# A change to a kernel

A Trainium2 kernel in raw Bass. Each change is traced through the code before it is run; then its result is given, and at the end why.

## The inputs

From the reference program:

~~~python
D_MODEL = 1024
BATCH = 1
SEQ = 256
DEPTH = 1
DEC_BATCH = 1
DEC_SEQ = 1024
PAST_LEN = 128
D_MIX = D_MODEL
CONV_W = D_MIX // 2
CONV_K = 3
N_HEADS = 4
V_DIM = (D_MIX // 2) // N_HEADS
QK_DIM = V_DIM // 2
QK_W = N_HEADS * QK_DIM
V_W = N_HEADS * V_DIM
N_GATES = 4
CHUNK = 128
N_EXPERTS = 16
EXPERT_FF = 1024
CAPACITY_FACTOR = 2
EPS = 1e-6
SPLITS = (CONV_W, 2 * CONV_W, 3 * CONV_W,
          3 * CONV_W + QK_W, 3 * CONV_W + 2 * QK_W,
          3 * CONV_W + 2 * QK_W + V_W, 3 * CONV_W + 2 * QK_W + 2 * V_W)
D_IN = 3 * CONV_W + 2 * QK_W + 2 * V_W + N_GATES * N_HEADS
kernel_name = "hybrid_conv_mlstm_ec_moe_encoder"
_drawn_inputs = setup_inputs
def setup_inputs(seed: int = 0) -> dict:
    key = jax.random.key(seed)
    ks = jax.random.split(key, 16)
    f32 = jnp.float32
    x_prompt = jax.random.normal(ks[0], (BATCH, SEQ, D_MODEL), f32)
    x_sample = jax.random.normal(ks[1], (DEC_BATCH, DEC_SEQ, D_MODEL), f32)
    norm1_g = 1.0 + 0.05 * jax.random.normal(ks[2], (DEPTH, D_MODEL), f32)
    w_in = jax.random.normal(ks[3], (DEPTH, D_MODEL, D_IN), f32) * D_MODEL ** -0.5
    conv_w = jax.random.normal(ks[4], (DEPTH, CONV_K, CONV_W), f32) * CONV_K ** -0.5
    i_bias = 0.1 * jax.random.normal(ks[5], (DEPTH, 2, N_HEADS), f32)
    f_bias = jnp.linspace(3.0, 6.0, N_HEADS, dtype=f32)[None, None, :] + \
        0.1 * jax.random.normal(ks[6], (DEPTH, 2, N_HEADS), f32)
    gate_bias = jnp.stack([i_bias[:, 0], f_bias[:, 0], i_bias[:, 1], f_bias[:, 1]], axis=1)
    head_norm_g = 1.0 + 0.05 * jax.random.normal(ks[7], (DEPTH, V_W), f32)
    w_out = jax.random.normal(ks[8], (DEPTH, D_MIX, D_MODEL), f32) * D_MIX ** -0.5
    norm2_g = 1.0 + 0.05 * jax.random.normal(ks[9], (DEPTH, D_MODEL), f32)
    w_router = jax.random.normal(ks[10], (DEPTH, D_MODEL, N_EXPERTS), f32) * D_MODEL ** -0.5
    w_gate = jax.random.normal(ks[11], (DEPTH, N_EXPERTS, D_MODEL, EXPERT_FF), f32) * D_MODEL ** -0.5
    w_up = jax.random.normal(ks[12], (DEPTH, N_EXPERTS, D_MODEL, EXPERT_FF), f32) * D_MODEL ** -0.5
    w_down = jax.random.normal(ks[13], (DEPTH, N_EXPERTS, EXPERT_FF, D_MODEL), f32) * EXPERT_FF ** -0.5
    final_g = 1.0 + 0.05 * jax.random.normal(ks[14], (D_MODEL,), f32)
    return {"x_prompt": x_prompt, "x_sample": x_sample, "norm1_g": norm1_g, "w_in": w_in,
            "conv_w": conv_w, "gate_bias": gate_bias, "head_norm_g": head_norm_g, "w_out": w_out,
            "norm2_g": norm2_g, "w_router": w_router, "w_gate": w_gate, "w_up": w_up,
            "w_down": w_down, "final_g": final_g}
def setup_inputs(seed=0):
    import zlib
    import numpy as np
    out = dict(_drawn_inputs(seed))
    spreads = {}
    factors = {'head_norm_g': 2.889, 'norm2_g': 3.206}
    for name, (base, spread) in spreads.items():
        noise = np.random.default_rng([zlib.crc32(name.encode()), seed]).standard_normal(out[name].shape)
        drawn = base * np.exp(spread * noise) if base else spread * noise
        out[name] = __import__('jax').numpy.asarray(drawn.astype(out[name].dtype))
    for name, factor in factors.items():
        out[name] = (out[name] * factor).astype(out[name].dtype)
    return out
~~~

## The kernel

This version passes the check below. Parts that the changes do not touch are left out, as marked.

~~~python
from contextlib import ExitStack
import concourse.bass as bass
from concourse import mybir
ALU = mybir.AluOpType
ACT = mybir.ActivationFunctionType
AX_X = mybir.AxisListType.X
F32 = mybir.dt.float32
F32R = mybir.dt.float32r
BF16 = mybir.dt.bfloat16
U32 = mybir.dt.uint32
P = 128
NEG = -1.0e30
# ... lines 13 to 19 left out
def hybrid_conv_mlstm_moe(nc, x_prompt, x_sample, norm1_g, w_in, conv_w, gate_bias, head_norm_g, w_out,
                          norm2_g, w_router, w_gate, w_up, w_down, final_g, y_prompt, y_sample):
    D = x_prompt.shape[2]
    SP_, SS_ = x_prompt.shape[1], x_sample.shape[1]
    T = SP_ + SS_
    KD = D // P
    NT = T // P
    NTP = SP_ // P
    CW = conv_w.shape[2]
    H = gate_bias.shape[2]
    DV = (D // 2) // H
    DK = DV // 2
    QK = H * DK
    VW = H * DV
    NE = w_gate.shape[1]
# ... lines 35 to 41 left out
    GATE_ROWS = 100
    ROWS = 36
# ... lines 44 to 48 left out
    qk_d = nc.dram_tensor("qk_d", (4, P, T), F32).ap()
    v_d = nc.dram_tensor("v_d", (T, VW), F32).ap()
    o_d = nc.dram_tensor("o_d", (T, VW), F32).ap()
# ... lines 52 to 58 left out
    groups = [(0, SP_)] + [(SP_ + i * 512, 512) for i in range(SS_ // 512)]
    BATCHES = [(0, 2), (2, 6), (6, NT)]
# ... lines 61 to 63 left out
    c_gates = c_o + VW
    CH = 256
    chunks = [("k", c_k, 0), ("q", c_q, 0)] + [("v", c_v + i * CH, i) for i in range(VW // CH)] + \
             [("o", c_o + i * CH, i) for i in range(VW // CH)]
# ... lines 68 to 78 stand in the diff
    for g in pgroups:
        if g[1] in EV_DVE:
            n_dve += 1
            ev_at.append(("dve", n_dve))
        else:
            n_act += 1
            ev_at.append(("act", n_act))
    NST = 4
    staged = [i for i, g in enumerate(pgroups) if g[1] in ("k", "q", "v", "o", "gb")]
    stage_no = {i: s for s, i in enumerate(staged)}
# ... lines 89 to 94 stand in the diff
        def sem(name):
            return out.enter_context(nc.semaphore(name))
        def keep(name, shape, dt=F32):
            return out.enter_context(nc.sbuf_tensor(name, shape, dt))
        psum = out.enter_context(nc.psum_tensor("psum", [P, 8, 512], F32))
        ident = keep("ident", [P, P])
        colS = keep("colS", [P, 36, 40])
# ... lines 102 to 118 stand in the diff
                for n, shape, dt in specs:
                    got[n] = s.enter_context(nc.sbuf_tensor(n, shape, dt))
                for part in inner:
                    with ExitStack() as t:
                        for n, shape, dt in part:
                            got[n] = t.enter_context(nc.sbuf_tensor(n, shape, dt))
            return got
        b = stage_buffers([
            ("hn_hi", [P, KD, T], F32R), ("hn_lo", [P, KD, T], F32R),
# ... lines 128 to 141 stand in the diff
            ("kTs", [P, 2, 2, P], F32), ("qz", [P, 2, H, P], F32), ("vs", [P, 2, H, VPAD], F32),
            ("og", [P, 2, VW], F32), ("negm", [P, 2, 2 * H, P], F32), ("inter", [P, 2, 4, P], F32),
            ("sts", [P, 2, 2, 2, VPAD], F32), ("cvs", [P, 2, CW // P, P], F32),
            ("X", [P, 2 * H, P], F32), ("E", [P, 2 * H, P], F32), ("SD", [P, 2 * H, P], F32),
            ("qs", [P, 2 * H, P], F32), ("hb", [P, H, DV], F32), ("ht", [P, H, DV], F32), ("junkh", [P, H, DV], F32),
            ("mix", [P, H, DV], F32), ("mxh", [P, 2, KD, P], F32R), ("mxl", [P, 2, KD, P], F32R),
# ... lines 148 to 151 left out
        RAW, RING = 8, 6
        PIECE = KD * CH
        f = stage_buffers([
            ("eraw", [P, RAW, PIECE], F32), ("ehi", [P, RING, PIECE], F32R), ("elo", [P, RING, PIECE], BF16),
            ("xg", [P, D], F32), ("xgp", [P, CH], F32),
            ("xc", [P, 2, KD, 2, NC], F32R), ("xb", [P, 2, KD, NC], BF16),
            ("gu", [P, 2, 2, 2, NC], F32), ("sg", [P, 2, NC], F32), ("hid", [P, KF, NC], F32),
            ("hc", [P, KF, 2, CAPS], F32R), ("hbf", [P, KF, CAPS], BF16),
            ("yt", [P, D], F32), ("yp", [P, CH], F32),
            ("idx", [P, 2, 2], U32), ("gcol", [P, 2], F32)])
        z = stage_buffers([("fx", [P, NT, D], F32), ("fq", [P, D], F32), ("gf", [P, D], F32),
# ... lines 163 to 169 stand in the diff
            "ld0 ld1 ld_mix0 ld_mix1 ld_x0 ld_x1 padded masked qs_done s_ps x_done e_done sd_done num_ps "
            "den_done hb_done ht_done hsum og_done mix_done mixT_ps mxh_done mxl_done o_ps x1_done "
# ... lines 172 to 176 left out
        x_in = (S["x_in0"], S["x_in1"], S["x_in2"])
        w_ind, stg = (S["w_in0"], S["w_in1"]), (S["st0"], S["st1"], S["st2"], S["st3"])
# ... lines 179 to 187 left out
        def rows_of(row):
            return row.partition_broadcast(P).rearrange("p a n -> p (a n)")
        seqs = [(0, NTP), (NTP, NT)]
# ... lines 191 to 193 left out
        def natural(ap2, lo, hi):
            return ap2[:, lo * P:hi * P]
        def reverse(ap2, lo, hi):
            return ap2[:, hi * P - 1:lo * P - 1:-1] if lo else ap2[:, hi * P - 1::-1]
# ... lines 198 to 216 left out
        def token_psum(bank, g):
            if g < 2:
                return psum[:, bank, :].rearrange("p (k t) -> p k t", k=4)
            return psum[:, bank, 0:CH].rearrange("p (c j t) -> p c j t", c=2, j=4)
# ... lines 221 to 242 stand in the diff
                    sp.wait_ge(S["rows_out"], 16 * 6)
                    for q in range(NST):
                        sp.wait_ge(stg[q], 16 * len([g for g in after_v if stage_no[g] % NST == q]))
                    with nc.allow_non_contiguous_dma(reason="decays by head"):
# ... lines 247 to 261 left out
            step_after = [5, 5] + [pgroups[g][0] + 1 for g in STATE_AT[:NT - 2]]
            for j in range(NCH + 1):
# ... lines 264 to 275 stand in the diff
                if n >= 2:
                    sp.wait_ge(S["num_ps"], n - 1)
# ... lines 278 to 303 left out
            sp.dma_start(d["hgb"][:, :], rows_of(head_norm_g)).then_inc(S["cst_in"], 16)
            sp.dma_start(d["g2b"][:, :], rows_of(norm2_g)).then_inc(S["cst_in"], 16)
# ... lines 306 to 312 left out
            sp.wait_ge(S["wo_lo"], KD)
# ... lines 314 to 345 left out
            sp.dma_start(z["gf"][:, :], rows_of(final_g.rearrange("(a d) -> a d", a=1))).then_inc(S["gf_in"], 16)
# ... lines 347 to 353 left out
        def _(pool):
            ch = Chain(pool, S["pool_ch"])
            ch(pool.memset(ident[:, :], 0.0))
            pool.affine_select(out=ident[:, :], in_=ident[:, :], compare_op=ALU.not_equal, fill=1.0, base=0,
                               pattern=[[-1, P]], channel_multiplier=1).then_inc(S["const"], 1)
            pool.memset(b["gbias"][:, :], 0.0).then_inc(S["zeroed"], 1)
# ... lines 360 to 374 stand in the diff
                who, n = ev_at[i]
                pool.wait_ge(S["ev_act"] if who == "act" else S["ev_dve"], n)
                if kind in ("k", "q"):
                    dst = qk_d[(2 if kind == "k" else 0) + m, :, t0:t0 + w]
                elif kind in ("v", "o"):
                    dst = (v_d if kind == "v" else o_d)[m * P:(m + 1) * P, part * CH:(part + 1) * CH]
# ... lines 381 to 387 stand in the diff
                        for dr in range(2):
                            rows, dst = slice(32 * dr, 32 * dr + H), slice(4 * dr, 4 * dr + 4)
                            pool.dma_start(negm_d[dst, :], b["R"][rows, 4, :]).then_inc(S["rows_out"], 16)
                            pool.dma_start(inter_d[dst, :], b["R"][rows, 3, :]).then_inc(S["rows_out"], 16)
                            last = (P - 1, 0)[dr]
                            pool.dma_start(decay_d[dst, :], b["R"][rows, 3, last::P][:, 0:NT]
                                           ).then_inc(S["rows_out"], 16)
# ... lines 395 to 405 left out
            for s in range(NST):
                pool.wait_ge(stg[s], 16 * len([i for i in staged if stage_no[i] % NST == s]))
# ... lines 408 to 495 left out
        @block.scalar
        def _(act):
# ... lines 498 to 577 stand in the diff
                        act.activation(colS[:, 12 * k:12 * k + n, 0:ROWS],
                                       psum[:, k, 0:480].rearrange("p (a c) -> p a c", c=40)[:, 0:n, 0:ROWS], ACT.Copy
                                       ).then_inc(S["col_done"], 1)
            barrier(act, 1)
            def exponentials(n):
# ... lines 583 to 585 left out
                act.activation(d["E"][:, :, :], d["X"][:, :, :], ACT.Exp).then_inc(S["e_done"], 1)
            def out_high(h):
                act.wait_ge(wo_in[h], 16)
                for k in range(4 * h, 4 * h + 4):
                    act.activation(d["woh"][:, k, :], d["woraw"][:, k, :], ACT.Copy).then_inc(S["wo_hi"], 1)
            exponentials(0)
            out_high(0)
            for n in range(NT + 2):
# ... lines 594 to 617 left out
                if n >= 2:
# ... lines 619 to 621 left out
                    act.activation(d["tkT"][:, :, :], psum[:, 1:3, :].rearrange("p a (k t) -> p (a k) t", k=4),
                                   ACT.Copy).then_inc(S["tkT_done"], 1)
# ... lines 624 to 635 left out
                if n < NT:
                    act.wait_ge(S["mixT_ps"], n + 1)
                    act.activation(d["mxh"][:, n % 2, 4:8, :], psum[:, 5, :].rearrange("p (k t) -> p k t", k=4),
                                   ACT.Copy).then_inc(S["mxh_done"], 1)
# ... lines 640 to 654 left out
            def tokens_high(e, s, g, bank):
                act.wait_ge(S["exT_ps"], 3 * e + g + 1)
                act.activation(token_slots(f["xc"][:, s, :, 0, :], g), token_psum(bank, g), ACT.Copy
                               ).then_inc(S["xc_hi"], 1)
            def y_out(e, last=False):
                act.wait_ge(S["dn_ps"], 4 * e + 4)
                act.wait_ge(S["idx_cp"], 1 + 3 * e + (2 if last else 3))
                for h in range(2):
                    act.activation(f["yt"][:, 512 * h:512 * h + 512], psum[:, 4 + h, :], ACT.Copy,
                                   scale=f["gcol"][:, 0:1])
# ... lines 665 to 715 left out
        def _(dve):
            ch = Chain(dve, S["dve_ch"])
            def inverse_root(r, v, t):
                ch(dve.tensor_scalar(v, v, EPS, None, ALU.add))
                ch(dve.tensor_scalar(r.bitcast(U32), v.bitcast(U32), -0.5, float(0x5f3759df), ALU.mult, ALU.add))
                c = 1.0
                for _ in range(3):
                    ch(dve.tensor_tensor(t, r, r, ALU.mult))
                    ch(dve.tensor_tensor(t, t, v, ALU.mult))
                    ch(dve.scalar_tensor_tensor(r, t, -3.0 * c * c, r, ALU.add, ALU.mult))
                    c = -2.0 * c ** 3
# ... lines 727 to 758 stand in the diff
                return t2[0:ROWS, :].rearrange("r (c t) -> r c t", t=P)
            def gate_rows():
                dve.wait_ge(S["zeroed"], 6)
                dve.wait_ge(S["soft"], 1)
                r = slice(64, GATE_ROWS)
                ch(dve.scalar_tensor_tensor(b["GA"][r, :], b["GA"][r, :], 0.0, b["TM"][r, :], ALU.min, ALU.subtract))
                dve.tensor_copy(b["LF"][0:H, :], b["GA"][64:64 + H, :])
                dve.tensor_copy(b["LI"][0:H, :], b["GA"][0:H, :])
                for lo, hi in seqs:
                    dve.tensor_copy(natural(b["LF"][32:32 + H, :], lo, hi), reverse(b["GA"][96:96 + H, :], lo, hi))
                    i = dve.tensor_copy(natural(b["LI"][32:32 + H, :], lo, hi),
                                        reverse(b["GA"][32:32 + H, :], lo, hi))
                ch(i)
                zero = zrow[:, 0:1].to_broadcast([ROWS, P])
                for c in range(NT):
                    t = slice(c * P, (c + 1) * P)
# ... lines 775 to 780 stand in the diff
                        ch(dve.memset(b["mst"][:, c:c + 1], 0.0))
                    else:
                        ch(dve.tensor_tensor(b["mst"][:, c:c + 1], last_col(b["MM"], c - 1),
                                             last_col(b["LF"], c - 1), ALU.add))
                    ch(dve.tensor_tensor_scan(b["MM"][:, t], b["LI"][:, t], zero, b["mst"][:, c:c + 1],
                                              ALU.max, ALU.add))
                ends = by_chunk(b["MM"])[:, :, P - 1:P].to_broadcast([ROWS, NT, P])
                dve.tensor_tensor(by_chunk(b["GA"]), by_chunk(b["LI"]), ends, ALU.subtract).then_inc(S["rows_t"], 1)
                dve.tensor_copy(b["R"][0:H, 0, :], b["LI"][0:H, :])
                dve.tensor_scalar(b["R"][0:H, 4, :], b["MM"][0:H, :], -1.0, None, ALU.mult)
                for lo, hi in seqs:
                    dve.tensor_copy(reverse(b["R"][32:32 + H, 0, :], lo, hi), natural(b["LI"][32:32 + H, :], lo, hi))
                    i = dve.tensor_scalar(reverse(b["R"][32:32 + H, 4, :], lo, hi),
                                          natural(b["MM"][32:32 + H, :], lo, hi), -1.0, None, ALU.mult)
                i.then_inc(S["rows_nat"], 1)
                dve.wait_ge(S["rows_nat"], 1)
                dve.tensor_tensor(by_chunk(b["LI"]), b["mst"][:, :].rearrange("r (c a) -> r c a", a=1)
                                  .to_broadcast([ROWS, NT, P]), by_chunk(b["MM"]), ALU.subtract
                                  ).then_inc(S["rows_t"], 1)
                dve.tensor_tensor(b["LF"][:, :], b["LF"][:, :], b["MM"][:, :], ALU.add).then_inc(S["rows_t"], 1)
# ... lines 801 to 814 left out
            def update_states(i):
                dve.wait_ge(S["u_ps"], i + 1)
                if i + 1 < NT:
                    if i >= 1:
                        dve.wait_ge(st_out[(i - 1) % 2], 32 * ((i - 1) // 2 + 1))
                    for dr, c in ((0, fwd[i]), (1, bwd[i])):
                        for pr in range(2):
# ... lines 822 to 824 left out
                            else:
                                k = dve.scalar_tensor_tensor(new, b["ST"][:, i % 2, dr, pr, 0:VA],
                                                             b["dcb"][:, dr, pr, c:c + 1],
                                                             psum[:, 1 + dr, VPAD * pr:VPAD * pr + VA],
# ... lines 829 to 844 stand in the diff
                        for col in (0, SP_ + 1, SP_ + 2, T + 3):
                            i = dve.memset(b["CU"][:, m, col:col + 1], 0.0)
                    ch(i)
                for i in of_chunk[j]:
                    if i in STATE_AT:
                        update_states(STATE_AT.index(i))
                    if i in KEYS_AT:
                        weigh_keys(KEYS_AT.index(i))
                    _, kind, part, m, t0, w = pgroups[i]
# ... lines 854 to 860 stand in the diff
                        dve.tensor_tensor(b["CU"][:, m, t0 + off:t0 + off + w], src, b["gcS"][:, m, t0:t0 + w], ALU.mult
                                          ).then_inc(S["ev_dve"], 1)
                        if i == of_chunk[j][-1]:
                            dve.wait_ge(S["ev_dve"], ev_at[i][1])
                            for mm in range(2):
                                for s0, n, o in ((0, SP_, 0), (SP_, SS_, 2)):
# ... lines 867 to 872 left out
                    else:
                        s = stage_no[i]
                        if s >= NST:
                            dve.wait_ge(stg[s % NST], 16 * (s // NST))
                        dve.tensor_tensor(b["stage"][:, s % NST, 0:w], src, b["CV"][:, m, t0:t0 + w], ALU.mult
                                          ).then_inc(S["ev_dve"], 1)
# ... lines 879 to 920 left out
            def out_low(h):
                for k in range(4 * h, 4 * h + 4):
                    dve.wait_ge(S["wo_hi"], k + 1)
                    dve.tensor_tensor(d["wol"][:, k, :], d["woraw"][:, k, :], d["woh"][:, k, :].bitcast(F32),
                                      ALU.subtract).then_inc(S["wo_lo"], 1)
# ... lines 926 to 929 left out
            for n in range(NT + 2):
# ... lines 931 to 988 left out
                if n < NT:
                    dve.wait_ge(S["mxh_done"], 2 * n + 2)
                    dve.tensor_tensor(d["mxl"][:, s, 4:8, :], psum[:, 5, :].rearrange("p (k t) -> p k t", k=4),
                                      d["mxh"][:, s, 4:8, :].bitcast(F32), ALU.subtract).then_inc(S["mxl_done"], 1)
                if 1 <= n <= NT:
# ... lines 994 to 1002 left out
                    dve.scalar_tensor_tensor(d["tk"][:, q, :], d["x1"][:, q, :], d["mt"][:, q, 1, :], d["g2b"][:, :],
                                             ALU.mult, ALU.mult).then_inc(S["tk_done"], 1)
# ... lines 1005 to 1035 left out
            dve.tensor_copy(IDX[:, :, :], by_expert(psum[:, 5, 0:2 * PROMPT])).then_inc(S["sel_done"], 1)
            dve.wait_ge(S["selT_ps"], 2)
            dve.tensor_copy(GC[:, :, :], by_expert(psum[:, 4, 0:2 * PROMPT])).then_inc(S["sel_done"], 1)
            def low(e, s, j):
                dve.wait_ge(S["ehi"], NB * e + j + 1)
                dve.tensor_tensor(f["elo"][:, j % RING, :], f["eraw"][:, raw_slot(s, j), :],
                                  f["ehi"][:, j % RING, :].bitcast(F32), ALU.subtract).then_inc(S["elo"], 1)
            def tokens_low(e, s, g, bank):
                dve.wait_ge(S["xc_hi"], 3 * e + g + 1)
                dve.tensor_tensor(token_slots(f["xc"][:, s, :, 1, :], g), token_psum(bank, g),
                                  token_slots(f["xc"][:, s, :, 0, :], g).bitcast(F32), ALU.subtract
                                  ).then_inc(S["xc_lo"], 1)
# ... lines 1048 to 1096 left out
            for n in range(NT):
# ... lines 1098 to 1101 left out
                dve.scalar_tensor_tensor(z["fx"][:, n, :], z["fx"][:, n, :], z["fs"][:, 1, n:n + 1], z["gf"][:, :],
                                         ALU.mult, ALU.mult).then_inc(S["f_y"], 1)
        @block.tensor
        def _(pe):
# ... lines 1106 to 1115 stand in the diff
                pe.wait_ge(l1[i % 2], 16 * 4 * (i // 2 + 1))
                if i == 0:
                    pe.wait_ge(S["col_done"], 3)
# ... lines 1119 to 1125 left out
            def chunk_sums(i):
# ... lines 1127 to 1129 left out
                for dr in range(2):
                    for pr in range(2):
                        for half in range(2):
                            h = 2 * pr + half
# ... lines 1134 to 1141 stand in the diff
                if i in KEYS_AT:
                    transpose_keys(KEYS_AT.index(i))
# ... lines 1144 to 1152 stand in the diff
                if i >= 4:
                    who, c = ev_at[i - 4]
                    pe.wait_ge(S["ev_act"] if who == "act" else S["ev_dve"], c)
                for k in range(KD):
                    if kind in ("v", "o"):
                        t = slice(m * P, (m + 1) * P)
# ... lines 1159 to 1180 stand in the diff
                        for q in range(3):
                            a = colslot(c, q)
                            tr = pe.transpose(psum[:, a // 12, (a % 12) * 40:(a % 12) * 40 + ROWS],
                                              b["R"][:, q, c * P:(c + 1) * P], ident[0:ROWS, 0:ROWS])
                            if a % 12 == 11 or a == 3 * NT - 1:
                                tr.then_inc(S["colT_ps"], 1)
# ... lines 1187 to 1272 left out
            pe.transpose(psum[:, 5, 0:SEL], GIF[:, :], ident[0:SEL, 0:SEL]).then_inc(S["selT_ps"], 1)
            pe.transpose(psum[:, 4, 0:SEL], GV[:, :], ident[0:SEL, 0:SEL]).then_inc(S["selT_ps"], 1)
# ... lines 1275 to 1283 left out
            def products(o, j, c, x, xb):
                hi = gate_up_tiles(f["ehi"][:, j % RING, :])
                lo = gate_up_tiles(f["elo"][:, j % RING, :])
# ... lines 1287 to 1358 left out
~~~

## The check

Each version is built for the chip and then run in the instruction-level simulator with its race detector on. The run must end, and the outputs must be finite and agree with the reference within bounds. A version can fail by a data race, a semaphore race, a deadlock, NaN or inf, wrong values, a read of memory that it has not written, or a refusal by the build. The simulator fills memory that was never written with NaN and refuses most reads of bytes that still belong to an earlier tile.

## Change 1, to the kernel above

~~~diff
--- before.py
+++ after.py
@@ -68,11 +68,14 @@
     for i in range(CW // CH):
         chunks += [("gc", c_gc + i * CH, i), ("u", c_u + i * CH, i), ("gb", c_gb + i * CH, i)]
     NCH = len(chunks)
-    pgroups = [(-1, "gate", 0, 0, t0, w) for t0, w in groups]
+    pgroups = []
+    for t0, w in groups:
+        pgroups += [(-1, "gate", 0, 0, t0, w)]
+        pgroups += [(j, chunks[j][0], 0, m, t0, w) for j in range(2) for m in range(2)]
     for j, (kind, _, part) in enumerate(chunks):
         if kind in ("v", "o"):
             pgroups += [(j, kind, part, t, 0, CH) for t in range(NT)]
-        else:
+        elif j >= 2:
             pgroups += [(j, kind, part, m, t0, w) for m in range(2) for t0, w in groups]
     EV_DVE = ("u", "gb")
     ev_at, n_act, n_dve = [], 0, 0
@@ -89,6 +92,7 @@
     of_chunk = {j: [i for i, g in enumerate(pgroups) if g[0] == j] for j in range(-1, NCH)}
     KEYS_AT = [of_chunk[5][0] + 4 * i for i in range(NT)]
     STATE_AT = [g + 3 for g in KEYS_AT]
+    EXPS_AT = [of_chunk[2][3], of_chunk[2][5], of_chunk[2][7]]
     after_v = [i for i in staged if pgroups[i][1] in ("k", "q", "v")]
     out = ExitStack()
     with out:
@@ -102,17 +106,6 @@
         zrow = keep("zrow", [ROWS, 1])
         aff = keep("aff", [P, NT, NE])
         logit_max = keep("logit_max", [P, NT, 4])
-        HALF2, PROMPT = 32, 64
-        SEL = PROMPT + NE
-        AFF = keep("AFF", [SEL, SS_ // 2])
-        GV = keep("GV", [SEL, P])
-        GI = keep("GI", [SEL, P], U32)
-        GIF = keep("GIF", [SEL, P])
-        GV2 = keep("GV2", [NE, P])
-        GI2 = keep("GI2", [NE, P])
-        from_first = keep("from_first", [NE, P])
-        GC = keep("GC", [P, NE, 2])
-        IDX = keep("IDX", [P, NE, 2], U32)
         def stage_buffers(specs, *inner):
             got = {}
             with ExitStack() as s:
@@ -128,14 +121,25 @@
             ("wraw", [P, 2, KD, CH], F32), ("whi", [P, 2, KD, CH], F32R), ("wlo", [P, 2, KD, CH], F32R),
             ("stage", [P, NST, 512], F32),
             ("graw", [P, KD, 4 * H], F32), ("gbias", [P, 1], F32), ("cw", [P, 3, CW // P], F32),
-            ("wg_hi", [P, KD, P], F32R), ("wg_lo", [P, KD, P], F32R), ("mst", [ROWS, NT], F32),
+            ("GA", [P, T], F32), ("g1c", [P, KD], F32), ("wg_hi", [P, KD, P], F32R), ("wg_lo", [P, KD, P], F32R), ("mst", [ROWS, NT], F32),
             ("st1", [P, 3, NT], F32)],
-            [("xa", [P, NT, D], F32), ("g1", [P, D], F32), ("sq1", [P, D], F32)],
-            [("R", [ROWS, 5, T], F32), ("GA", [P, T], F32), ("LI", [ROWS, T], F32), ("LF", [ROWS, T], F32),
+            [("xa", [P, NT, D], F32), ("sq1", [P, D], F32)],
+            [("R", [ROWS, 5, T], F32), ("LI", [ROWS, T], F32), ("LF", [ROWS, T], F32),
              ("MM", [ROWS, T], F32), ("TM", [P, T], F32)],
             [("gcS", [P, 2, T], F32), ("CU", [P, 2, T + 4], F32), ("CV", [P, 2, T], F32),
              ("kT1", [P, 2, 2, 2, P], F32), ("v1", [P, 2, 2, H, VPAD], F32), ("wk", [P, 2, H, DK], F32),
              ("ST", [P, 2, 2, 2, VPAD], F32), ("dcb", [P, 2, 2, NT], F32)])
+        HALF2, PROMPT = 32, 64
+        SEL = PROMPT + NE
+        AFF = keep("AFF", [SEL, SS_ // 2])
+        GV = keep("GV", [SEL, P])
+        GI = keep("GI", [SEL, P], U32)
+        GIF = keep("GIF", [SEL, P])
+        GV2 = keep("GV2", [NE, P])
+        GI2 = keep("GI2", [NE, P])
+        from_first = keep("from_first", [NE, P])
+        GC = keep("GC", [P, NE, 2])
+        IDX = keep("IDX", [P, NE, 2], U32)
         d = stage_buffers([
             ("woh", [P, KD, D], F32R), ("wol", [P, KD, D], F32R),
             ("masks", [P, 2, P], F32), ("hgb", [P, VW], F32), ("g2b", [P, D], F32), ("wr", [P, KD, NE], F32),
@@ -163,7 +167,7 @@
                            ("fs", [P, 4, NT], F32)])
         S = {n: sem("s_" + n) for n in (
             "bar act_ch dve_ch pool_ch "
-            "x_in0 x_in1 x_in2 g1_in xg_done const zeroed small_in sumsq xn_done xT_ps hn_hi hn_lo "
+            "x_in0 x_in1 x_in2 g1_in g1_small const zeroed small_in sumsq xn_done xT_ps hn_hi hn_lo "
             "w_in0 w_in1 wg_hi wg_lo w_hi w_lo proj ev_act ev_dve st0 st1 st2 st3 "
             "soft rows_t rows_exp rows_nat rows_out colT_ps "
             "cst_in dcb_in col_done wo_in0 wo_in1 wo_hi wo_lo l1_0 l1_1 kT_ps wk_done u_ps st_upd st_out0 st_out1 "
@@ -221,22 +225,33 @@
         block = out.enter_context(nc.Block())
         @block.sync
         def _(sp):
-            for i, (lo, hi) in enumerate(BATCHES):
+            def load_tokens(i):
+                lo, hi = BATCHES[i]
                 for n in range(lo, hi):
                     sp.dma_start(b["xa"][:, n, :], x_chunk[n]).then_inc(x_in[i], 16)
-                if i == 0:
-                    sp.dma_start(b["g1"][:, :], rows_of(norm1_g)).then_inc(S["g1_in"], 16)
-                if i == 1:
-                    sp.wait_ge(S["zeroed"], 1)
-                    with nc.allow_non_contiguous_dma(reason="gate columns, biases and taps"):
-                        sp.dma_start(b["graw"][:, :, :], w_in[0, :, c_gates:c_gates + 4 * H]
-                                     .rearrange("(k p) n -> p k n", p=P)).then_inc(S["small_in"], 16)
-                        for row, g in ((0, 0), (32, 2), (64, 1), (96, 3)):
-                            sp.dma_start(b["gbias"][row:row + H, 0:1], gate_bias[0, g, :]
-                                         .rearrange("(h a) -> h a", a=1)).then_inc(S["small_in"], 16)
-                        for k in range(3):
-                            sp.dma_start(b["cw"][:, k, :], conv_w[0, k, :].rearrange("(c p) -> p c", p=P)
-                                         ).then_inc(S["small_in"], 16)
+            def load_chunk(j):
+                if j >= 2:
+                    sp.wait_ge(S["w_lo"], j - 1)
+                col = chunks[j][1]
+                sp.dma_start(b["wraw"][:, j % 2, :, :], w_in[0, :, col:col + CH]
+                             .rearrange("(k p) n -> p k n", p=P)).then_inc(w_ind[j % 2], 16)
+            load_tokens(0)
+            sp.wait_ge(S["zeroed"], 1)
+            with nc.allow_non_contiguous_dma(reason="gate columns, gains, biases and taps"):
+                sp.dma_start(b["g1c"][:, :], norm1_g[0].rearrange("(k p) -> p k", p=P)).then_inc(S["g1_in"], 16)
+                sp.dma_start(b["graw"][:, :, :], w_in[0, :, c_gates:c_gates + 4 * H]
+                             .rearrange("(k p) n -> p k n", p=P)).then_inc(S["g1_in"], 16)
+            load_chunk(0)
+            load_tokens(1)
+            load_chunk(1)
+            with nc.allow_non_contiguous_dma(reason="biases and taps"):
+                for row, g in ((0, 0), (32, 2), (64, 1), (96, 3)):
+                    sp.dma_start(b["gbias"][row:row + H, 0:1], gate_bias[0, g, :]
+                                 .rearrange("(h a) -> h a", a=1)).then_inc(S["small_in"], 16)
+                for k in range(3):
+                    sp.dma_start(b["cw"][:, k, :], conv_w[0, k, :].rearrange("(c p) -> p c", p=P)
+                                 ).then_inc(S["small_in"], 16)
+            load_tokens(2)
             def load_state_step(i):
                 if i == 0:
                     sp.wait_ge(S["colT_ps"], 3)
@@ -264,12 +279,8 @@
                 for i in range(NT):
                     if step_after[i] == j - 1:
                         load_state_step(i)
-                if j < NCH:
-                    if j >= 2:
-                        sp.wait_ge(S["w_lo"], j - 1)
-                    col = chunks[j][1]
-                    sp.dma_start(b["wraw"][:, j % 2, :, :], w_in[0, :, col:col + CH]
-                                 .rearrange("(k p) n -> p k n", p=P)).then_inc(w_ind[j % 2], 16)
+                if 2 <= j < NCH:
+                    load_chunk(j)
             barrier(sp, 1)
             def load_scan(n):
                 s, t = n % 2, tokens_of(n)
@@ -360,15 +371,11 @@
             ch(pool.memset(zrow[:, :], 0.0))
             pool.memset(b["wg_hi"][:, :, :].bitcast(F32), 0.0).then_inc(S["zeroed"], 1)
             pool.memset(b["wg_lo"][:, :, :].bitcast(F32), 0.0).then_inc(S["zeroed"], 1)
-            pool.wait_ge(S["g1_in"], 16)
-            for n in range(NT):
-                pool.wait_ge(S["sumsq"], n + 1)
-                pool.tensor_tensor(b["xa"][:, n, :], b["xa"][:, n, :], b["g1"][:, :], ALU.mult
-                                   ).then_inc(S["xg_done"], 1)
-            pool.wait_ge(S["hn_lo"], NT)
-            pool.memset(b["R"][:, :, :], 0.0).then_inc(S["zeroed"], 1)
-            pool.memset(b["LF"][:, :], 0.0).then_inc(S["zeroed"], 1)
-            pool.memset(b["LI"][:, :], 0.0).then_inc(S["zeroed"], 1)
+            def clear_rows():
+                pool.wait_ge(S["hn_lo"], NT)
+                pool.memset(b["R"][:, :, :], 0.0).then_inc(S["zeroed"], 1)
+                pool.memset(b["LF"][:, :], 0.0).then_inc(S["zeroed"], 1)
+                pool.memset(b["LI"][:, :], 0.0).then_inc(S["zeroed"], 1)
             def store_group(i):
                 _, kind, part, m, t0, w = pgroups[i]
                 s = stage_no[i] % NST
@@ -381,7 +388,9 @@
                 else:
                     dst = conv_d[2 * part + m, :, t0:t0 + w]
                 pool.dma_start(dst, b["stage"][:, s, 0:w]).then_inc(stg[s], 16)
-                if i == of_chunk[1][-1]:
+                if i == of_chunk[1][2]:
+                    clear_rows()
+                if i == of_chunk[2][-1]:
                     pool.wait_ge(S["rows_nat"], 1)
                     pool.wait_ge(S["rows_exp"], 9)
                     with nc.allow_non_contiguous_dma(reason="one decay a chunk"):
@@ -498,80 +507,105 @@
             ch = Chain(act, S["act_ch"])
             def tokens_high(n):
                 act.wait_ge(S["xT_ps"], n + 1)
-                act.activation(b["hn_hi"][:, :, n * P:(n + 1) * P], psum[:, 2 * (n % 3):2 * (n % 3) + 2, :]
+                act.activation(b["hn_hi"][:, :, n * P:(n + 1) * P], psum[:, 2 * (n % 2):2 * (n % 2) + 2, :]
                                .rearrange("p a (k t) -> p (a k) t", k=4), ACT.Copy).then_inc(S["hn_hi"], 1)
-            for lo, hi in BATCHES:
-                act.wait_ge(x_in[BATCHES.index((lo, hi))], 16 * (hi - lo))
+            def token_sums(i, lo, hi):
+                act.wait_ge(x_in[i], 16 * (BATCHES[i][1] - BATCHES[i][0]))
                 for n in range(lo, hi):
                     if n >= 1:
                         act.wait_ge(S["sumsq"], n)
                     act.activation(b["sq1"][:, :], b["xa"][:, n, :], ACT.Square, scale=D ** -0.5,
                                    accum_out=b["st1"][:, 0, n:n + 1]).then_inc(S["sumsq"], 1)
-                if lo == 0:
-                    for n in range(lo, hi):
-                        tokens_high(n)
-                elif hi < NT:
-                    act.wait_ge(S["small_in"], 16 * 8)
-                    act.wait_ge(S["zeroed"], 3)
-                    for row, g in ((0, 0), (32, 2), (64, 1), (96, 3)):
-                        w = act.activation(b["wg_hi"][:, :, row:row + H], b["graw"][:, :, g * H:(g + 1) * H], ACT.Copy)
-                    w.then_inc(S["wg_hi"], 1)
-            for n in range(BATCHES[0][1], NT):
-                tokens_high(n)
             def split_high(j):
                 act.wait_ge(w_ind[j % 2], 16 * (j // 2 + 1))
                 if j >= 2:
                     act.wait_ge(S["proj"], of_chunk[j - 2][-1] + 1)
-                act.activation(b["whi"][:, j % 2, :, :], b["wraw"][:, j % 2, :, :], ACT.Copy).then_inc(S["w_hi"], 1)
+                for k in range(KD):
+                    w = act.activation(b["whi"][:, j % 2, k, :], b["wraw"][:, j % 2, k, :], ACT.Copy,
+                                       scale=b["g1c"][:, k:k + 1])
+                w.then_inc(S["w_hi"], 1)
+            def evict(i):
+                j, kind, part, m, t0, w = pgroups[i]
+                act.wait_ge(S["proj"], i + 1)
+                src = psum[:, 4 + i % 4, 0:w]
+                if kind in ("k", "q", "v", "o"):
+                    s = stage_no[i]
+                    if s >= NST:
+                        act.wait_ge(stg[s % NST], 16 * (s // NST))
+                    dst = b["stage"][:, s % NST, 0:w]
+                if kind == "gate":
+                    if i == 0:
+                        act.wait_ge(S["small_in"], 16 * 7)
+                    e = act.activation(b["GA"][0:GATE_ROWS, t0:t0 + w], psum[0:GATE_ROWS, 4 + i % 4, 0:w],
+                                       ACT.Identity, bias=b["gbias"][0:GATE_ROWS, 0:1])
+                elif kind == "q":
+                    e = act.activation(dst, src, ACT.Copy, scale=DK ** -0.5)
+                elif kind == "o":
+                    e = act.activation(dst, src, ACT.Sigmoid)
+                elif kind == "gc":
+                    if part == 0 and m == 0 and t0 == 0:
+                        act.wait_ge(S["colT_ps"], 3)
+                        act.wait_ge(S["rows_out"], 16 * 6)
+                    if part > 0:
+                        act.wait_ge(S["ev_dve"], ev_at[of_chunk[j - 2][-1]][1])
+                    e = act.activation(b["gcS"][:, m, t0:t0 + w], src, ACT.Copy)
+                else:
+                    e = act.activation(dst, src, ACT.Copy)
+                e.then_inc(S["ev_act"], 1)
+            token_sums(0, 0, 2)
+            act.wait_ge(S["zeroed"], 3)
+            act.wait_ge(S["g1_small"], 1)
+            for row, g in ((0, 0), (32, 2), (64, 1), (96, 3)):
+                w = act.activation(b["wg_hi"][:, :, row:row + H], b["graw"][:, :, g * H:(g + 1) * H], ACT.Copy)
+            w.then_inc(S["wg_hi"], 1)
             split_high(0)
-            for j in range(-1, NCH):
-                if 0 <= j < NCH - 1:
+            tokens_high(0)
+            tokens_high(1)
+            token_sums(1, 2, 6)
+            split_high(1)
+            for i in range(3):
+                evict(i)
+            tokens_high(2)
+            tokens_high(3)
+            evict(3)
+            token_sums(2, 6, 7)
+            tokens_high(4)
+            evict(4)
+            token_sums(2, 7, 8)
+            tokens_high(5)
+            token_sums(2, 8, NT)
+            evict(5)
+            evict(6)
+            tokens_high(6)
+            tokens_high(7)
+            evict(7)
+            tokens_high(8)
+            evict(8)
+            tokens_high(9)
+            for i in range(9, len(pgroups)):
+                j, kind = pgroups[i][0], pgroups[i][1]
+                if j >= 2 and i == of_chunk[j][0] and j + 1 < NCH:
                     split_high(j + 1)
-                for i in of_chunk[j]:
-                    _, kind, part, m, t0, w = pgroups[i]
-                    if kind in EV_DVE:
-                        continue
-                    act.wait_ge(S["proj"], i + 1)
-                    src = psum[:, 4 + (i + 2) % 4, 0:w]
-                    if kind in ("k", "q", "v", "o"):
-                        s = stage_no[i]
-                        if s >= NST:
-                            act.wait_ge(stg[s % NST], 16 * (s // NST))
-                        dst = b["stage"][:, s % NST, 0:w]
-                    if kind == "gate":
-                        if i == 0:
-                            act.wait_ge(S["hn_lo"], NT)
-                        e = act.activation(b["GA"][0:GATE_ROWS, t0:t0 + w], psum[0:GATE_ROWS, 4 + (i + 2) % 4, 0:w],
-                                           ACT.Identity, bias=b["gbias"][0:GATE_ROWS, 0:1])
-                    elif kind == "q":
-                        e = act.activation(dst, src, ACT.Copy, scale=DK ** -0.5)
-                    elif kind == "o":
-                        e = act.activation(dst, src, ACT.Sigmoid)
-                    elif kind == "gc":
-                        if part == 0 and m == 0 and t0 == 0:
-                            act.wait_ge(S["colT_ps"], 3)
-                            act.wait_ge(S["rows_out"], 16 * 6)
-                        if part > 0:
-                            act.wait_ge(S["ev_dve"], ev_at[of_chunk[j - 2][-1]][1])
-                        e = act.activation(b["gcS"][:, m, t0:t0 + w], src, ACT.Copy)
-                    else:
-                        e = act.activation(dst, src, ACT.Copy)
-                    e.then_inc(S["ev_act"], 1)
-                if j == -1:
-                    act.wait_ge(S["ev_act"], 3)
+                if kind not in EV_DVE:
+                    evict(i)
+                if i == of_chunk[-1][-1]:
+                    act.wait_ge(S["ev_act"], i + 1)
                     r = slice(64, GATE_ROWS)
                     ch(act.activation(b["TM"][r, :], b["GA"][r, :], ACT.Abs))
                     ch(act.activation(b["TM"][r, :], b["TM"][r, :], ACT.Exp, scale=-1.0))
                     act.activation(b["TM"][r, :], b["TM"][r, :], ACT.Ln, bias=1.0).then_inc(S["soft"], 1)
-                if j == 0:
+                if i == of_chunk[0][-1]:
+                    split_high(2)
+                if i in EXPS_AT:
+                    k = EXPS_AT.index(i)
+                    q, src, scale = ((1, b["GA"], 1.0), (3, b["LI"], 1.0), (2, b["LF"], -1.0))[k]
                     act.wait_ge(S["zeroed"], 4)
-                    for k, (q, src, scale) in enumerate(((1, b["GA"], 1.0), (3, b["LI"], 1.0), (2, b["LF"], -1.0))):
-                        act.wait_ge(S["rows_t"], k + 1)
-                        act.activation(b["R"][0:H, q, :], src[0:H, :], ACT.Exp, scale=scale).then_inc(S["rows_exp"], 1)
-                        for lo, hi in seqs:
-                            act.activation(reverse(b["R"][32:32 + H, q, :], lo, hi), natural(src[32:32 + H, :], lo, hi),
-                                           ACT.Exp, scale=scale).then_inc(S["rows_exp"], 1)
-                if j == 1:
+                    act.wait_ge(S["rows_t"], k + 1)
+                    act.activation(b["R"][0:H, q, :], src[0:H, :], ACT.Exp, scale=scale).then_inc(S["rows_exp"], 1)
+                    for lo, hi in seqs:
+                        act.activation(reverse(b["R"][32:32 + H, q, :], lo, hi), natural(src[32:32 + H, :], lo, hi),
+                                       ACT.Exp, scale=scale).then_inc(S["rows_exp"], 1)
+                if i == of_chunk[3][2]:
                     for k in range(3):
                         act.wait_ge(S["colT_ps"], k + 1)
                         n = min(12, 3 * NT - 12 * k)
@@ -727,32 +761,45 @@
                 ch(dve.tensor_scalar(r, r, 1.0 / c, None, ALU.mult))
             def tokens_low(n):
                 dve.wait_ge(S["hn_hi"], n + 1)
-                dve.tensor_tensor(b["hn_lo"][:, :, n * P:(n + 1) * P], psum[:, 2 * (n % 3):2 * (n % 3) + 2, :]
+                dve.tensor_tensor(b["hn_lo"][:, :, n * P:(n + 1) * P], psum[:, 2 * (n % 2):2 * (n % 2) + 2, :]
                                   .rearrange("p a (k t) -> p (a k) t", k=4),
                                   b["hn_hi"][:, :, n * P:(n + 1) * P].bitcast(F32), ALU.subtract
                                   ).then_inc(S["hn_lo"], 1)
-            for lo, hi in BATCHES:
+            def scale_tokens(i):
+                lo, hi = BATCHES[i]
                 dve.wait_ge(S["sumsq"], hi)
                 inverse_root(b["st1"][:, 1, lo:hi], b["st1"][:, 0, lo:hi], b["st1"][:, 2, lo:hi])
                 for n in range(lo, hi):
-                    dve.wait_ge(S["xg_done"], n + 1)
                     dve.tensor_scalar(b["xa"][:, n, :], b["xa"][:, n, :], b["st1"][:, 1, n:n + 1], None, ALU.mult
                                       ).then_inc(S["xn_done"], 1)
-                if 0 < lo and hi < NT:
-                    dve.wait_ge(S["wg_hi"], 1)
-                    for row, g in ((0, 0), (32, 2), (64, 1), (96, 3)):
-                        w = dve.tensor_tensor(b["wg_lo"][:, :, row:row + H], b["graw"][:, :, g * H:(g + 1) * H],
-                                              b["wg_hi"][:, :, row:row + H].bitcast(F32), ALU.subtract)
-                    w.then_inc(S["wg_lo"], 1)
-                if hi < NT:
-                    for n in range(lo, hi):
-                        tokens_low(n)
-            for n in range(*BATCHES[-1]):
-                tokens_low(n)
             def split_low(j):
                 dve.wait_ge(S["w_hi"], j + 1)
-                dve.tensor_tensor(b["wlo"][:, j % 2, :, :], b["wraw"][:, j % 2, :, :],
-                                  b["whi"][:, j % 2, :, :].bitcast(F32), ALU.subtract).then_inc(S["w_lo"], 1)
+                for k in range(KD):
+                    w = dve.scalar_tensor_tensor(b["wlo"][:, j % 2, k, :], b["wraw"][:, j % 2, k, :],
+                                                 b["g1c"][:, k:k + 1], b["whi"][:, j % 2, k, :].bitcast(F32),
+                                                 ALU.mult, ALU.subtract)
+                w.then_inc(S["w_lo"], 1)
+            dve.wait_ge(S["g1_in"], 32)
+            dve.tensor_tensor(b["graw"][:, :, :], b["graw"][:, :, :], b["g1c"][:, :].rearrange("p (k a) -> p k a", a=1)
+                              .to_broadcast([P, KD, 4 * H]), ALU.mult).then_inc(S["g1_small"], 1)
+            scale_tokens(0)
+            tokens_low(0)
+            tokens_low(1)
+            dve.wait_ge(S["wg_hi"], 1)
+            for row, g in ((0, 0), (32, 2), (64, 1), (96, 3)):
+                w = dve.tensor_tensor(b["wg_lo"][:, :, row:row + H], b["graw"][:, :, g * H:(g + 1) * H],
+                                      b["wg_hi"][:, :, row:row + H].bitcast(F32), ALU.subtract)
+            w.then_inc(S["wg_lo"], 1)
+            split_low(0)
+            scale_tokens(1)
+            tokens_low(2)
+            tokens_low(3)
+            split_low(1)
+            tokens_low(4)
+            tokens_low(5)
+            scale_tokens(2)
+            for n in range(6, NT):
+                tokens_low(n)
             def last_col(t2, c):
                 return t2[0:ROWS, (c + 1) * P - 1:(c + 1) * P]
             def by_chunk(t2):
@@ -775,6 +822,7 @@
                     i = dve.tensor_tensor_scan(b["LF"][:, t], b["LF"][:, t], zero, 0.0, ALU.add, ALU.add)
                 ch(i)
                 ch(dve.tensor_tensor(b["LI"][:, :], b["LI"][:, :], b["LF"][:, :], ALU.subtract))
+                split_low(2)
                 for c in range(NT):
                     t = slice(c * P, (c + 1) * P)
                     if c in starts:
@@ -829,16 +877,14 @@
                                                              ALU.mult, ALU.add)
                     k.then_inc(S["st_upd"], 1)
                     dve.wait_ge(S["st_upd"], i + 2)
-            split_low(0)
-            for j in range(-1, NCH):
-                if 0 <= j < NCH - 1:
+            gate_rows()
+            for j in range(2, NCH):
+                if j + 1 < NCH:
                     split_low(j + 1)
-                if j == 0:
-                    gate_rows()
-                if j >= 0 and of_chunk[j][0] == KEYS_AT[0]:
+                if of_chunk[j][0] == KEYS_AT[0]:
                     dve.wait_ge(S["colT_ps"], 3)
                     dve.wait_ge(S["rows_out"], 16 * 6)
-                if j >= 0 and chunks[j][0] == "gc" and chunks[j][2] == 0:
+                if chunks[j][0] == "gc" and chunks[j][2] == 0:
                     dve.wait_ge(S["colT_ps"], 3)
                     dve.wait_ge(S["rows_out"], 16 * 6)
                     for m in range(2):
@@ -854,7 +900,7 @@
                     if kind not in EV_DVE:
                         continue
                     dve.wait_ge(S["proj"], i + 1)
-                    src = psum[:, 4 + (i + 2) % 4, 0:w]
+                    src = psum[:, 4 + i % 4, 0:w]
                     off = 1 if t0 < SP_ else 3
                     if kind == "u":
                         dve.wait_ge(S["ev_act"], ev_at[of_chunk[j - 1][-1]][1])
@@ -1106,10 +1152,10 @@
             pe.wait_ge(S["const"], 1)
             def transpose_tokens(n):
                 pe.wait_ge(S["xn_done"], n + 1)
-                if n >= 3:
-                    pe.wait_ge(S["hn_lo"], n - 2)
+                if n >= 2:
+                    pe.wait_ge(S["hn_lo"], n - 1)
                 for k in range(KD):
-                    i = pe.transpose(psum[:, 2 * (n % 3) + k // 4, (k % 4) * P:(k % 4 + 1) * P],
+                    i = pe.transpose(psum[:, 2 * (n % 2) + k // 4, (k % 4) * P:(k % 4 + 1) * P],
                                      b["xa"][:, n, k * P:(k + 1) * P], ident[:, :])
                 i.then_inc(S["xT_ps"], 1)
             def transpose_keys(i):
@@ -1134,8 +1180,9 @@
                             mm = pe.matmul(psum[64 * half:64 * half + 64, 1 + dr, VPAD * pr:VPAD * pr + VA],
                                            b["wk"][:, dr, h, :], b["v1"][:, i % 2, dr, h, 0:VA], start=True, stop=True)
                 mm.then_inc(S["u_ps"], 1)
-            for n in range(BATCHES[1][1]):
-                transpose_tokens(n)
+            AFTER = {2: (2, 3), 3: (4,), 4: (5,), 6: (6, 7), 7: (8,), 8: (9,)}
+            transpose_tokens(0)
+            transpose_tokens(1)
             for i, (j, kind, part, m, t0, w) in enumerate(pgroups):
                 if i in STATE_AT:
                     chunk_sums(STATE_AT.index(i))
@@ -1144,9 +1191,6 @@
                 if kind == "gate":
                     if i == 0:
                         pe.wait_ge(S["wg_lo"], 1)
-                    if i == 1:
-                        for n in range(*BATCHES[2]):
-                            transpose_tokens(n)
                     pe.wait_ge(S["hn_lo"], (t0 + w) // P)
                 elif i == of_chunk[j][0]:
                     pe.wait_ge(S["w_lo"], j + 1)
@@ -1159,22 +1203,24 @@
                         xh, xl = b["hn_hi"][:, k, t], b["hn_lo"][:, k, t]
                         wh, wl = b["whi"][:, j % 2, k, :], b["wlo"][:, j % 2, k, :]
                         pairs = ((xh, wh), (xh, wl), (xl, wh))
-                        o = psum[:, 4 + (i + 2) % 4, 0:w]
+                        o = psum[:, 4 + i % 4, 0:w]
                     else:
                         t = slice(t0, t0 + w)
                         xh, xl = b["hn_hi"][:, k, t], b["hn_lo"][:, k, t]
                         if kind == "gate":
                             wh, wl = b["wg_hi"][:, k, 0:GATE_ROWS], b["wg_lo"][:, k, 0:GATE_ROWS]
-                            o = psum[0:GATE_ROWS, 4 + (i + 2) % 4, 0:w]
+                            o = psum[0:GATE_ROWS, 4 + i % 4, 0:w]
                         else:
                             c = slice(m * P, (m + 1) * P)
                             wh, wl = b["whi"][:, j % 2, k, c], b["wlo"][:, j % 2, k, c]
-                            o = psum[:, 4 + (i + 2) % 4, 0:w]
+                            o = psum[:, 4 + i % 4, 0:w]
                         pairs = ((wh, xh), (wh, xl), (wl, xh))
                     for a, (lhs, rhs) in enumerate(pairs):
                         mm = pe.matmul(o, lhs, rhs, start=(k == 0 and a == 0), stop=(k == KD - 1 and a == 2))
                 mm.then_inc(S["proj"], 1)
-                if i == of_chunk[1][-1]:
+                for n in AFTER.get(i, ()):
+                    transpose_tokens(n)
+                if i == of_chunk[2][-1]:
                     pe.wait_ge(S["rows_nat"], 1)
                     pe.wait_ge(S["rows_exp"], 9)
                     for c in range(NT):
~~~

### Trace

1. The hunks, in order.
 - `pgroups`: gate groups interleave with the k and q groups. `EXPS_AT` is new.
 - The keeps AFF to IDX move after `b`. GA moves to the outer list, g1c is added, g1 is dropped.
 - `xg_done` becomes `g1_small`.
 - SP: new load order, `load_chunk`, g1c and graw on `g1_in`, seven DMAs on `small_in`.
 - Pool: the gain multiply goes; `clear_rows` and the row stores move.
 - ACT: `split_high` scales by g1c; a hand-written eviction order; exponentials spread out; colS copies later.
 - DVE: graw scaled, `split_low` with g1c, a new order, `split_low(2)` inside `gate_rows`, loop from 2.
 - PE: token banks `2 * (n % 2)`, projection banks `4 + i % 4`, the `AFTER` table, colT later.

2. Indices. T=1280, NT=10, groups (0,256), (256,512), (768,512). Gates are 0, 5, 10. Chunk 0 is 1,2,6,7,11,12; chunk 1 is 3,4,8,9,13,14; chunk 2 is 15..24; chunk 3 is 25..34; chunk 5 starts at 45. EXPS_AT is 18, 20, 22. The old layout had 3+12+30=45 before chunk 5, so KEYS_AT and STATE_AT keep their values. Groups 0..14 are all evicted by ACT, in index order, so `ev_at` matches the increments.

3. Space. The moved keeps hold 2048+4·512+3·512... counted exactly: AFF 2048, GV, GI, GIF 1536, GV2, GI2, from_first 1536, GC and IDX 256, together 5376 bytes. The outer list of `b` grows by 5120+32=5152, and no inner part grows. So `b` ends no higher, and `d` starts where it did.

4. Does AFF, now over hn_hi's bytes, get written while `b` is live? The printed Pool prologue writes only ident, gbias, zrow, wg_hi and wg_lo. The printed uses of GIF, GV, IDX and GC stand in the later selection code, after the barriers. The first write of AFF is in left-out lines; nothing printed puts it early.

5. Gain path. `dve.wait_ge(S["g1_in"], 32)` needs both DMAs in full. graw is scaled in place, then `g1_small`. ACT waits for it before wg_hi and before `split_high(0)`, so g1c is ordered for ACT too. DVE's wg_lo reads graw after `wg_hi`. `ACT.Copy` with a [P,1] scale stands in the passing `y_out`. The low part is wraw·g − whi, the residue of the scaled weight, and the normalised tokens are no longer scaled: the product is the same. The Trainium skill gives ScalarE and VectorE strict FIFO queues, so one increment on the eighth slice stands behind the others.

6. Hang at the start? ACT: sums 0..1, wg_hi, w_hi=1, tokens_high 0,1, sums 2..5, w_hi=2, evict 0,1,2. PE: transposes 0,1, gate 0 after wg_lo and hn_lo 2, group 1 after w_lo 1. DVE reaches tokens_low 0,1, wg_lo and `split_low(0)` using only ACT work already issued. `evict(0)` needs small_in 112, which is 4+3=7 DMAs, and SP issues them behind only zeroed≥1. No cycle.

7. Middle. After group 2 PE transposes 2,3: xn_done 3,4 from `scale_tokens(1)`, whose sumsq 6 precedes evict 0 on ACT; hn_lo 1,2 are there. ACT tokens_high 2,3; DVE tokens_low 2,3 then w_lo=2; PE group 3, transpose 4 on hn_lo 3. ACT evict 3, sum 6, tokens_high 4, evict 4, sum 7, tokens_high 5 (transpose 5 on hn_lo 4), sums 8,9. DVE tokens_low 4,5, then `scale_tokens(2)` with sumsq 10. PE gate 5 on hn_lo 6, group 6, transposes 6,7 on hn_lo 5,6; ACT evict 5,6, tokens 6,7. Group 7, transpose 8 on hn_lo 7; group 8, transpose 9 on hn_lo 8. ACT's `evict(7); tokens_high(8); evict(8); tokens_high(9)` matches. Gate 10 gets hn_lo 10.

8. Could Pool's `clear_rows` block a stage slot? It runs after the store DMA of group 8 is issued. Slots: 1..4 take 0..3, 6..9 take 0..3, 11..14 again. hn_lo 10 needs only evictions up to 8, whose slots are freed by stores 1 to 3. Group 14 needs store 9, which follows `clear_rows`, which by then can pass. zeroed still totals 6. Closed.

9. PSUM. Tokens use banks 0..3, projections 4..7, so they never share. Transpose n waits hn_lo n−1, the DVE read of n−2, itself after ACT's hn_hi. Projection i waits the eviction of i−4. The colT banks 0..2 come after group 24, long after hn_lo 10.

10. Aliases. R, LI and LF lie over xa; `clear_rows` waits hn_lo 10, which follows every transpose and sum. GA is written at group 0 while xa lives, and no longer shares its bytes. TM is written after proj 11, which PE issues after hn_lo 10. gcS, CU, CV, kT1, v1, ST over R, LI, LF, MM, TM: writers wait colT_ps 3 and rows_out 96. colT waits rows_exp 9, which follows rows_t 3, the last read of MM.

11. Rows. `soft` waits ev_act 11, covering all gates. DVE in `gate_rows` meets `split_low(2)`, needing w_hi 3: ACT issues it after evict 12, waiting proj 13, and wraw 0 is reloaded on w_lo 1. ACT does not wait for rows_t until group 18, past that point, but group 15 needs w_lo 3, which DVE gives before rows_t. `split_high(3)` at group 15 waits proj 15. Exponentials at 18, 20, 22 wait rows_t 1, 2, 3, which need nothing further from ACT.

12. Ends. PE at 24 waits rows_exp 9, issued by ACT at 22. Pool at store 24 likewise. ACT copies colS after evict 27, with colT behind 24, and PE's key transposes wait col_done 3 at 45. SP at j=6 loads states 0 and 1, then chunk 6 behind w_lo 5. Splits 0..11 all occur once on both engines. The taps cw are ordered for DVE through ACT's small_in wait and ev_act.

13. Forecast: no fault follows from the printed lines. The riskiest new access is the early write of GA while tokens still stand in xa; its move to the outer list closes it. A residual risk sits in left-out lines touching AFF or `small_in`. A pass is expected.

Verdict before the run: it passes the check (chance of passing: 85 in 100).

### Result

The version passed the check. It also gave the right result on a Trainium2 chip.

## Why change 1 passed

A near version deadlocked:

~~~text
DeadlockException: Deadlock detected!
simulate(): machine quiescent with 50 timeline(s) still parked — deadlock:
  core 0 I-1105: parked on SemWait { wait: SyncWait { sync_type: semaphore, id: 126, ant_name: Some("s_st0"), wait_mode: sem_ge_imm, wait_value: Some(16), wait_reg: None }, receive_overhead_ns: 8 }
  core 0 I-2270: parked on SemWait { wait: SyncWait { sync_type: semaphore, id: 115, ant_name: Some("s_hn_hi"), wait_mode: sem_ge_imm, wait_value: Some(7), wait_reg: None }, receive_overhead_ns: 7 }
[cut]
~~~

From that version to this one:

~~~diff
--- before.py
+++ after.py
@@ -372,8 +372,9 @@
             pool.memset(b["wg_hi"][:, :, :].bitcast(F32), 0.0).then_inc(S["zeroed"], 1)
             pool.memset(b["wg_lo"][:, :, :].bitcast(F32), 0.0).then_inc(S["zeroed"], 1)
-            pool.wait_ge(S["hn_lo"], NT)
-            pool.memset(b["R"][:, :, :], 0.0).then_inc(S["zeroed"], 1)
-            pool.memset(b["LF"][:, :], 0.0).then_inc(S["zeroed"], 1)
-            pool.memset(b["LI"][:, :], 0.0).then_inc(S["zeroed"], 1)
+            def clear_rows():
+                pool.wait_ge(S["hn_lo"], NT)
+                pool.memset(b["R"][:, :, :], 0.0).then_inc(S["zeroed"], 1)
+                pool.memset(b["LF"][:, :], 0.0).then_inc(S["zeroed"], 1)
+                pool.memset(b["LI"][:, :], 0.0).then_inc(S["zeroed"], 1)
             def store_group(i):
                 _, kind, part, m, t0, w = pgroups[i]
@@ -388,4 +389,6 @@
                     dst = conv_d[2 * part + m, :, t0:t0 + w]
                 pool.dma_start(dst, b["stage"][:, s, 0:w]).then_inc(stg[s], 16)
+                if i == of_chunk[1][2]:
+                    clear_rows()
                 if i == of_chunk[2][-1]:
                     pool.wait_ge(S["rows_nat"], 1)
~~~

The new order could most easily break in a ring of waits over the four `stage` slots. Staged groups 1, 2, 3, 4 fill slots 0 to 3, and group 6 is the fifth, so `evict(6)` needs `act.wait_ge(stg[s % NST], 16 * (s // NST))`: `s_st0` at 16. ACT issues it before `tokens_high(6)`, whose increment brings `hn_hi` to 7.

In the near version Pool reached `pool.wait_ge(S["hn_lo"], NT)` before any store. `s_st0` stayed short of 16, ACT stood in `evict(6)`, and DVE stood in `tokens_low(6)` on `dve.wait_ge(S["hn_hi"], n + 1)`. The message prints both waits: `s_st0` at 16 and `s_hn_hi` at 7. Pool's part is cut from it, but the differing lines supply it.

Here the wait sits in `clear_rows`, called after the store with `i == of_chunk[1][2]`, group 8. Stores 1, 2 and 3 free slots 0, 1 and 2 for groups 6, 7 and 8. After `evict(8)` ACT needs no further slot before `tokens_high(9)`, so `hn_lo` reaches 10. The rule comes from the code: a store that a producer needs must not stand behind a wait on that producer's later work.

The trace in hindsight. Step 8 decided it: it asked whether `clear_rows` could block a stage slot, counted the slots, and closed it with "`hn_lo` 10 needs only evictions up to 8, whose slots are freed by stores 1 to 3". The recount agrees: groups 6, 7 and 8 reuse the slots of groups 1, 2 and 3. Step 7 supplied the ACT order on which that count rests.

Steps 4 and 13 left AFF's first write and `small_in` to left-out lines; the run with the race detector on settles both doubts for the simulator, and the chip gave the right result.

To carry over. When evictions into a small ring of slots are interleaved with earlier work on the same engine, count which stores must be issued before that work ends, and check that the storing queue has no wait on its end ahead of them.
